# A change to a kernel

A Trainium2 kernel in Tile. Each change is traced through the code before it is run; then its result is given, and at the end why.

## The inputs

From the reference program:

~~~python
D_MODEL = 1024
BATCH = 1
SEQ = 512
DEPTH = 1
CHUNK = 64
D_CONV = 512
CONV_WIDTH = 31
N_HEADS = 8
HEAD_DIM = 64
D_ATTN = N_HEADS * HEAD_DIM
D_MIX = D_CONV + D_ATTN
Q_BLOCK = 128
D_FF = 2816
EPS = 1e-6
N_IN = 2 * D_CONV + 3 * D_ATTN + N_HEADS
kernel_name = "hybrid_conv_fox_macaron_block"
_drawn_inputs = setup_inputs
def setup_inputs(seed: int = 0) -> dict:
    key = jax.random.key(seed)
    ks = jax.random.split(key, 24)
    f32 = jnp.float32
    def nrm(k, shape, scale):
        return jax.random.normal(k, shape, f32) * scale
    def gain(k, shape):
        return 1.0 + 0.05 * jax.random.normal(k, shape, f32)
    L = DEPTH
    return {
        "x": jax.random.normal(ks[0], (BATCH, SEQ, D_MODEL), f32),
        "ffn1_norm": gain(ks[1], (L, D_MODEL)),
        "ffn1_w13": nrm(ks[2], (L, D_MODEL, 2 * D_FF), D_MODEL ** -0.5),
        "ffn1_w2": nrm(ks[3], (L, D_FF, D_MODEL), D_FF ** -0.5),
        "mix_norm": gain(ks[4], (L, D_MODEL)),
        "w_in": nrm(ks[5], (L, D_MODEL, N_IN), D_MODEL ** -0.5),
        "conv_w": nrm(ks[6], (L, CONV_WIDTH, D_CONV), CONV_WIDTH ** -0.5),
        "conv_b": nrm(ks[7], (L, D_CONV), 0.02),
        "conv_ln_g": gain(ks[8], (L, D_CONV)),
        "conv_ln_b": nrm(ks[9], (L, D_CONV), 0.02),
        "forget_b": jax.random.uniform(ks[10], (L, N_HEADS), f32, minval=1.0, maxval=4.0),
        "out_norm_conv": gain(ks[11], (L, D_CONV)),
        "out_norm_attn": gain(ks[12], (L, D_ATTN)),
        "w_out": nrm(ks[13], (L, D_MIX, D_MODEL), D_MIX ** -0.5),
        "ffn2_norm": gain(ks[14], (L, D_MODEL)),
        "ffn2_w13": nrm(ks[15], (L, D_MODEL, 2 * D_FF), D_MODEL ** -0.5),
        "ffn2_w2": nrm(ks[16], (L, D_FF, D_MODEL), D_FF ** -0.5),
        "final_norm": gain(ks[17], (D_MODEL,)),
    }
def setup_inputs(seed=0):
    import zlib
    import numpy as np
    out = dict(_drawn_inputs(seed))
    spreads = {}
    factors = {'conv_b': 2.867, 'conv_ln_b': 5.665, 'ffn2_norm': 3.948}
    for name, (base, spread) in spreads.items():
        noise = np.random.default_rng([zlib.crc32(name.encode()), seed]).standard_normal(out[name].shape)
        drawn = base * np.exp(spread * noise) if base else spread * noise
        out[name] = __import__('jax').numpy.asarray(drawn.astype(out[name].dtype))
    for name, factor in factors.items():
        out[name] = (out[name] * factor).astype(out[name].dtype)
    return out
~~~

## The kernel

This version passes the check below. Parts that the changes do not touch are left out, as marked.

~~~python
from contextlib import ExitStack, contextmanager
import numpy as np
import concourse.bass as bass
import concourse.tile as tile
from concourse import mybir
from concourse._compat import with_exitstack
F32 = mybir.dt.float32
F32R = mybir.dt.float32r
BF16 = mybir.dt.bfloat16
AF = mybir.ActivationFunctionType
ALU = mybir.AluOpType
AX = mybir.AxisListType
P = 128
T = 512
D = 1024
KD = D // P
FF = 2816
NJ = FF // P
HALF = NJ // 2
GROUPS = (tuple(range(8)), tuple(range(11, 19)), (8, 9, 10, 19, 20, 21))
TH = T // 2
DC = 512
NC = DC // P
TAPS = 31
U = 576
H = 8
HD = 64
NT = T // P
VC = 260
EPS = 1e-6
BIG = 1e30
ORDER = "c0 c1 c2 v c3 a0 a1 n a2 a3 w0 w1 w2 w3"
EARLY = 2
PIECE = 2
WARM = 10
DVE_CONV = (1, 3)
STACK = (2, 3)
STORES = ((0, 3), (3, 6), (6, 8))
LAST = ((0, 2), (2, 5), (5, 8))
SPLIT_TILES = 3
LOADS, SPLITS, MISC, PT = 3, 2, 1, 1
BUFS = {"ew": 3, "sm": 4, "sq": 2, "pT": 4}
SEM = {"V": 0.05, "S": 0.05, "G": 0.05, "PE": 0.2, "Q": 2.0}
SAME = {"V": 0.03, "S": 0.02, "G": 0.06, "PE": 0.0, "Q": 0.0}
OVERLAP = {"V": 0.08, "S": 0.1, "G": 0.0, "PE": 0.0, "Q": 0.0}
TILED, UNTILED = 0.1, 0.17
PENALTY = 40.0
URGENT_IN, URGENT_STATS, URGENT_V, URGENT_LF, URGENT_LN, URGENT_END = 20.0, 200.0, 200.0, 200.0, 200.0, 200.0
URGENT_Q, URGENT_OUT, URGENT, URGENT_X = 3.0, 3.0, 80.0, 50.0
G_FFN1, G_MIX, G_FFN2, G_FINAL, G_OC, G_OA, G_LNG, G_LNB, G_CB = 0, 8, 16, 24, 32, 36, 40, 44, 48
G_CW = 52
G_FB = G_CW + NC * TAPS
N_G = G_FB + H
def f32(ap):
    return ap.bitcast(F32)
class View:
    _bytes = np.empty(0, np.uint8)
    def __init__(self, buf, steps, at):
        self.buf, self.steps, self.at = buf, steps, at
    def __getitem__(self, key):
        return View(self.buf, self.steps + [lambda ap: ap[key]], self.at[key])
    def bitcast(self, dt):
        return View(self.buf, self.steps + [lambda ap: ap.bitcast(dt)], self.at)
    def split2(self):
        return View(self.buf, self.steps + [lambda ap: ap.rearrange("p (a b) -> p a b", a=2)],
                    self.at.reshape(self.at.shape[0], 2, -1))
    def over(self, n):
        return View(self.buf, self.steps + [lambda ap: ap.unsqueeze(1).to_broadcast([P, n, ap.shape[-1]])],
                    self.at)
    def columns(self, n):
        return View(self.buf, self.steps + [lambda ap: ap.to_broadcast([P, n])], self.at)
    def spread(self, n):
        return View(self.buf, self.steps + [lambda ap: ap.to_broadcast([n, T])], self.at)
    def ap(self):
        if self.buf.tile is None:
            self.buf.tile = self.buf.make()
        ap = self.buf.tile[:]
        for step in self.steps:
            ap = step(ap)
        return ap
    def region(self):
        row = self.buf.row
        p0, f0 = divmod(self.at.__array_interface__["data"][0] - self.buf.base, row)
        p1, f1 = p0 + self.at.shape[0], f0 + 1
        for n, st in zip(self.at.shape[1:], self.at.strides[1:]):
            f1 += (n - 1) * st
        return p0, p1, f0, f1
    @property
    def n(self):
        return self.at[0].size
class Buf:
    def __init__(self, make, dt, slots):
        self.make, self.dt, self.slots, self.tile = make, dt, slots, None
        self.uses, self.left, self.psum = [], 0, False
class Slots:
    def __init__(self, n):
        self.free, self.queue = [0.0] * n, []
class Op:
    def __init__(self, engine):
        self.engine, self.emits, self.cost, self.table = engine, [], 0.0, None
        self.before, self.after, self.bufs = {}, [], []
        self.rank, self.waits, self.start, self.end, self.follows = 0.0, 0, 0.0, None, None
        self.port, self.tiled, self.late, self.bytes = 0.0, 1.0, 0.0, 0
class Plan:
    SEM, SWITCH = 0.15, 1.3
    def __init__(self, tc):
        self.tc, self.ops, self.tags, self.joined, self.urgency, self.psum = tc, [], {}, None, 0.0, None
    def tile(self, pool, shape, dt, tag, name, bufs=1):
        slots = self.tags.setdefault((id(pool), tag), Slots(bufs))
        buf = Buf(lambda: pool.tile(shape, dt, tag=tag, name=name, bufs=bufs), dt, slots)
        slots.queue.append(buf)
        buf.psum = pool is self.psum
        size = int(np.prod(shape))
        if View._bytes.size < size:
            View._bytes = np.empty(size, np.uint8)
        at = View._bytes[:size].reshape(shape)
        buf.base, buf.row = at.__array_interface__["data"][0], size // shape[0]
        buf.keep = at
        return View(buf, [], at)
    def engine(self, name, target):
        return Engine(self, name, target)
    @contextmanager
    def urgent(self, by):
        before, self.urgency = self.urgency, by if self.urgency == 0.0 else self.urgency
        yield
        self.urgency = before
    def join(self, engine, follows=None):
        self.joined = None
        if engine is not None:
            self.joined = Op(engine)
            self.joined.follows = follows
        return self.joined
    def record(self, engine, target, method, args, kwargs):
        op = self.joined
        if op is None:
            op = Op(engine)
        if not op.emits:
            self.ops.append(op)
            op.rank = op.urgent = self.urgency
        out = kwargs.get("out", args[0] if args else None)
        writes = [out, kwargs.get("accum_out")]
        if method == "tensor_tensor_reduce":
            writes.append(args[-1])
        writes = [w for w in writes if isinstance(w, View)]
        reads = [v for v in list(args) + list(kwargs.values())
                 if isinstance(v, View) and not any(v is w for w in writes)]
        for views, is_write in ((reads, False), (writes, True)):
            for v in views:
                p0, p1, f0, f1 = v.region()
                kept = []
                for use in v.buf.uses:
                    o, w, a0, a1, b0, b1, at = use
                    if ((is_write or w) and a0 < p1 and p0 < a1 and b0 < f1 and f0 < b1
                            and np.shares_memory(at, v.at)):
                        if o is not op:
                            op.before[id(o)] = o
                        if is_write and p0 <= a0 and a1 <= p1 and f0 <= b0 and b1 <= f1:
                            continue
                    kept.append(use)
                kept.append((op, is_write, p0, p1, f0, f1, v.at))
                v.buf.uses = kept
                if v.buf not in op.bufs:
                    op.bufs.append(v.buf)
        cost, table = self.price(op, engine, method, args, kwargs, out)
        op.cost += cost
        op.table = table or op.table
        def emit():
            real = [a.ap() if isinstance(a, View) else a for a in args]
            kw = {k: a.ap() if isinstance(a, View) else a for k, a in kwargs.items()}
            ins = getattr(target, method)(*real, **kw)
            self.tc.stamp_issue_order_token(ins.ins, engine)
        op.emits.append(emit)
    def price(self, op, engine, method, args, kwargs, out):
        n = out.n if isinstance(out, View) else 512
        if engine == "PE":
            if method != "matmul":
                return n * 0.00084, None
            part = args[1].at[0].size / P
            if args[1].buf.dt != F32:
                return 0.0133 + n / 2400.0, None
            if part > 0.5:
                return 2 * max(0.02 + n * 0.00069, 0.1), None
            op.tiled = part
            return (0.13 if part > 0.3 else 0.084) * max(n, 64) / P, None
        if method == "dma_start" and engine != "Q":
            return 0.1, None
        psum = any(isinstance(v, View) and v.buf.psum for v in list(args) + list(kwargs.values()))
        if engine == "S":
            cost = (0.143 if psum else 0.2) + n * 0.00083
            if method == "copy":
                return cost, None
            if isinstance(kwargs.get("scale"), View) or isinstance(kwargs.get("bias"), View):
                cost += 0.09
            if "accum_out" in kwargs:
                op.late = 0.1
            return cost, None if args[2] in (AF.Copy, AF.Square, AF.Identity) else args[2]
        if engine == "G":
            op.port = 1.0
            return 0.1 + n * (0.00233 if method.startswith("tensor_") else 0.0008), None
        if engine == "Q":
            op.bytes += n * 4 * P
            return 0.4, None
        if method == "tensor_tensor_scan":
            return 0.06 + n * 0.0022, None
        if method == "reciprocal":
            return 0.15 + n * 0.0062, None
        if method in ("tensor_copy", "tensor_scalar") and not psum:
            return 0.15 + n * 0.0006, None
        if not psum:
            op.port = 1.0
        if method == "scalar_tensor_tensor":
            return 0.15 + n * 0.00118, None
        return 0.15 + n * 0.00105, None
    def schedule(self):
        ops = self.ops
        for i, op in enumerate(ops):
            op.index = i
            for o in op.before.values():
                o.after.append(op)
            op.waits = len(op.before)
            for b in op.bufs:
                b.left += 1
        for op in reversed(ops):
            op.rank += op.cost + max((o.rank - o.urgent + (self.SEM if o.engine != op.engine else 0.0)
                                     for o in op.after), default=0.0)
        for op in ops:
            if op.follows is not None:
                op.rank = op.follows.rank
        engines = sorted({op.engine for op in ops})
        clock = dict.fromkeys(engines, 0.0)
        port = {"V": 0.0, "G": 0.0}
        tiled, bus = 1.0, 0.0
        ready = {e: [] for e in engines}
        table = None
        held = set()
        for op in ops:
            if not op.waits:
                ready[op.engine].append(op)
        order = []
        def earliest(op):
            t = 0.0
            for o in op.before.values():
                t = max(t, o.end + (SAME if o.engine == op.engine else SEM)[o.engine])
            for b in op.bufs:
                if id(b) not in held:
                    if b.slots.queue[0] is not b or not b.slots.free:
                        return None
                    t = max(t, min(b.slots.free))
            return t
        while len(order) < len(ops):
            best = None
            for e in engines:
                pick = None
                for op in ready[e]:
                    t = earliest(op)
                    if t is None:
                        continue
                    t = max(t, clock[e])
                    rank = op.rank
                    if op.table is not None and op.table != table:
                        rank -= PENALTY
                    key = (t, -rank, op.index)
                    if pick is None or key < pick[0]:
                        pick = (key, t, op)
                if pick and (best is None or pick[1] < best[1]):
                    best = pick
            _, t, op = best
            e = op.engine
            ready[e].remove(op)
            cost = op.cost
            if op.table is not None and op.table != table:
                table = op.table
                cost += self.SWITCH
            if e == "PE" and op.tiled != tiled:
                cost += TILED if tiled == 1.0 else UNTILED
                tiled = op.tiled
            if op.port:
                cost += max(0.0, port["G" if e == "V" else "V"] - t)
            op.start, op.end = t, t + cost + op.late
            clock[e] = t + cost - (0.0 if op.late else OVERLAP[e])
            if op.port:
                port[e] = t + cost - (0.1 if e == "G" else 0.0)
            if e == "Q":
                bus = op.end = max(bus, t) + op.bytes / 330e3
            order.append(op)
            for b in op.bufs:
                if id(b) not in held:
                    held.add(id(b))
                    b.slots.queue.pop(0)
                    b.slots.free.remove(min(b.slots.free))
                b.left -= 1
                if b.left == 0:
                    b.slots.free.append(max(u[0].end for u in b.uses if u[0].end is not None) + self.SEM)
            for o in op.after:
                o.waits -= 1
                if o.waits == 0:
                    ready[o.engine].append(o)
        return order
    def run(self):
        order = self.schedule()
        for op in order:
            for emit in op.emits:
                emit()
class Engine:
    def __init__(self, plan, name, target):
        self.plan, self.name, self.target = plan, name, target
    def __getattr__(self, method):
        return lambda *args, **kwargs: self.plan.record(self.name, self.target, method, args, kwargs)
@with_exitstack
def block_kernel(ctx: ExitStack, tc, x_d, w13a, w2a, wag, wvf, wqk, wo, w13b, w2b, par_d, out_d):
    nc = tc.nc
    plan = Plan(tc)
    V, S, PE = plan.engine("V", nc.vector), plan.engine("S", nc.scalar), plan.engine("PE", nc.tensor)
    G, Q = plan.engine("G", nc.gpsimd), plan.engine("Q", nc.sync)
    sb = ctx.enter_context(tc.tile_pool(name="sb", bufs=1))
    pp = ctx.enter_context(tc.tile_pool(name="pp", bufs=1, space=bass.MemoryType.PSUM))
    plan.psum = pp
    dr = ctx.enter_context(tc.tile_pool(name="dr", bufs=1, space=bass.MemoryType.DRAM))
    def tile_(shape, tag, name, bufs=1, dt=F32):
        return plan.tile(sb, shape, dt, tag, name, bufs)
    def bank(tag, name, bufs=1):
        return plan.tile(pp, [P, T], F32, tag, name, bufs)
    def product_bank(name):
        return bank("mm", name, 3)
    def slot(n, name, dt=F32):
        return tile_([P, T], f"r{n}", name, 1, dt)
    par = tile_([P, N_G], "par", "par")
    with plan.urgent(7000.0):
        S.dma_start(out=par[:, :G_MIX], in_=par_d[:, :G_MIX])
    Q.dma_start(out=par[:, G_MIX:], in_=par_d[:, G_MIX:])
    x_all = tile_([P, KD, T], "x", "x")
    xs = [x_all[:, k] for k in range(KD)]
    ones = tile_([P, P], "ones", "ones")
    G.memset(ones, 1.0)
    warm = bank("cv", "warm")
    for i in range(WARM):
        PE.matmul(warm[:, :P], ones, ones, start=True, stop=True)
    mean = tile_([P, 32], "mean", "mean")
    G.memset(mean, 1.0 / DC)
    eps = tile_([P, 1], "eps", "eps")
    G.memset(eps, EPS)
    scrap = tile_([P, 57], "scrap", "scrap")[:, :1]
    with plan.urgent(6000.0):
        S.activation(scrap, eps, AF.Sqrt)
    ident = tile_([P, P], "ident", "ident")
    G.affine_select(out=ident, in_=ones, pattern=[[-1, P]], compare_op=ALU.is_equal, fill=0.0,
                    base=0, channel_multiplier=1)
    ident16 = tile_([P, P], "ident16", "ident16", 1, BF16)
    G.affine_select(out=ident16, in_=ones, pattern=[[-1, P]], compare_op=ALU.is_equal, fill=0.0,
                    base=0, channel_multiplier=1)
    sel = tile_([P, NT, P], "sel", "sel")
    G.memset(sel, 0.0)
    mask16 = tile_([P, P], "mask16", "mask16", 1, BF16)
    G.affine_select(out=mask16, in_=sel[:, 0], pattern=[[-1, P]], compare_op=ALU.is_ge, fill=BIG,
                    base=0, channel_multiplier=1)
    for g in range(NT):
        G.memset(sel[32 * g:32 * g + 1, g], 1.0)
    def down(w2, js, d):
        pieces = []
        for j in js:
            half, k = divmod(j, HALF)
            if pieces and pieces[-1][1] == KD * half + d and pieces[-1][3] == k:
                pieces[-1][3] = k + 1
            else:
                pieces.append([w2, KD * half + d, k, k + 1])
        return pieces
    units = []
    for w13, w2 in ((w13a, w2a), (w13b, w2b)):
        for g in range(len(GROUPS) + 1):
            for i, j in enumerate(GROUPS[g] if g < len(GROUPS) else [None] * (KD // 2)):
                if j is not None:
                    units += [([(w13, 2 * j + n, 0, KD)], P) for n in range(2)]
                if g and i < KD // 2:
                    units += [(down(w2, GROUPS[g - 1], d), P) for d in (2 * i, 2 * i + 1)]
        if w13 is w13a:
            for piece in ORDER.split():
                n = int(piece[1:] or 0)
                units += {"c": [([(wag, 2 * n + i, 0, KD)], P) for i in range(2)],
                          "v": [([(wvf, i, 0, KD // 2)], VC) for i in range(4)],
                          "a": [([(wqk, 2 * n + i, 0, KD)], P) for i in range(2)],
                          "n": [], "w": [([(wo, 2 * n + i, 0, KD)], P) for i in range(2)]}[piece[0]]
    taken = [0]
    def wide(shape, *args):
        c = shape[2]
        return tile_([P, shape[1], c + -c % 16], *args)[:, :, :c]
    def load(pieces, c, raw, a=0):
        for src, idx, k0, k1 in pieces:
            Q.dma_start(out=raw[:, a:a + k1 - k0, :c],
                        in_=src[idx].rearrange("p (k c) -> p k c", c=c)[:, k0:k1])
            a += k1 - k0
    def raw_unit():
        i = taken[0]
        taken[0] += 1
        pieces, c = units[i]
        raw = wide([P, sum(p[3] - p[2] for p in pieces), c], "raw", f"raw{i}", LOADS)
        load(pieces, c, raw)
        return raw
    def cast(hi, lo, raw):
        S.copy(hi, raw)
        V.tensor_sub(lo, raw, f32(hi))
        return hi, lo
    def unit(raw=None):
        raw = raw or raw_unit()
        shape, n = list(raw.at.shape), taken[0]
        hi = wide(shape, "whi", f"whi{n}", SPLITS, F32R)
        lo = wide(shape, "wlo", f"wlo{n}", SPLITS, F32R)
        return cast(hi, lo, raw)
    def load_and_split(i, raw, hi, lo, a, b):
        (src, idx, _, _), = units[i][0]
        load([(src, idx, a, b)], P, raw, a)
        cast(hi[:, a:b], lo[:, a:b], raw[:, a:b])
    xh = [tile_([P, T], f"xh{k}", f"xh{k}", 1, F32R) for k in range(KD)]
    xl = [tile_([P, T], f"xl{k}", f"xl{k}", 1, F32R) for k in range(KD)]
    def split(hi, lo, src, gain):
        S.activation(hi, src, AF.Copy, scale=gain)
        V.scalar_tensor_tensor(lo, src, gain, f32(hi), ALU.mult, ALU.subtract)
    def split_x(k, g):
        split(xh[k], xl[k], xs[k], par[:, g + k:g + k + 1])
    class Stats:
        def __init__(self, name, n, tag="sq", tokens=T, place=("misc", MISC)):
            self.name, self.n, self.i, self.tag = name, n, 0, tag
            self.acc, self.ps, self.first, self.wait = None, None, True, []
            self.w, self.place = tokens // NT, place
        def square(self, src, engine=S):
            sq = tile_([P, T], self.tag, f"sq_{self.name}{self.i}", BUFS[self.tag])[:, :NT * self.w]
            with plan.urgent(URGENT_STATS):
                if engine is S:
                    S.activation(sq, src, AF.Square)
                else:
                    engine.tensor_tensor(sq, src, src, ALU.mult)
            self.i += 1
            return sq
        def add(self, src, engine=V):
            if self.acc is None:
                self.acc = tile_([P, T], "ssq", f"ssq_{self.name}", 2)
                S.activation(self.acc, src, AF.Square)
            else:
                sq = self.square(src)
                with plan.urgent(URGENT_STATS):
                    engine.tensor_add(self.acc, self.acc, sq)
        def sum(self, pieces, last, weight=None):
            w = self.w
            if self.ps is None:
                self.ps = bank(self.place[0], f"ssq_{self.name}", self.place[1])
            with plan.urgent(URGENT_STATS):
                plan.join("PE")
                for n, piece in enumerate(pieces):
                    for g in range(NT):
                        PE.matmul(self.ps[32 * g:32 * (g + 1), :w], (ones if weight is None else weight)[:, :32],
                                  piece[:, g * w:(g + 1) * w], start=self.first,
                                  stop=last and n == len(pieces) - 1)
                    self.first = False
                plan.join(None)
        def pair(self, piece, last, weight=None):
            self.wait.append(piece)
            if len(self.wait) == 2 or last:
                self.sum(self.wait, last, weight)
                self.wait = []
        def spread(self, c):
            w = self.w
            pb = bank(self.place[0], f"rb_{self.name}", self.place[1])[:, :NT * w]
            plan.join("PE")
            for g in range(NT):
                PE.matmul(pb[:, g * w:(g + 1) * w], sel[:, g], c, start=True, stop=True)
            plan.join(None)
            return pb
        def rstd(self, keep=True):
            if self.acc is not None:
                self.sum([self.acc] + self.wait, True)
            w = self.w
            with plan.urgent(URGENT_STATS):
                c = self.compact = tile_([P, P], "rc", f"rc_{self.name}", 2)[:, :w]
                S.activation(c, self.ps[:, :w], AF.Sqrt, bias=eps, scale=1.0 / self.n)
# ... lines 474 to 481 left out
    def in_turn(step):
        for o in stream:
            step.before[id(o)] = o
# ... lines 485 to 516 left out
    def seven(name, d, hidden):
# ... lines 518 to 523 left out
        def form(what, tag, raw):
            t = (tile_([P, 2, n, P], tag, f"{name}{what}{d}", 1, F32R) if what == "A22" else
                 None)
            h, l = (t[:, 0], t[:, 1]) if t is not None else \
                (tile_(shape, tag[m], f"{name}{what}{m}{d}", 1, F32R) for m in range(2))
            w[what] = cast(h, l, raw)
# ... lines 530 to 539 left out
        def seventh(ps, a, b):
            parts = [h[b] for h in hidden]
            product(ps, w[a], [p[0] for p in parts], [p[1] for p in parts])
# ... lines 543 to 547 left out
        seventh(p1, "A11", "B11")
        with plan.urgent(URGENT_X):
            S.copy(sums[:, t1], p1)
        seventh(p24[:, t1], "A12", "B21")
        seventh(p6, "S2", "T2")
        with plan.urgent(URGENT_X):
            V.tensor_add(sums[:, t2], p6, sums[:, t1])
        seventh(p73[:, t1], "S3", "T3")
        seventh(p5[:, t1], "S1", "T1")
        with plan.urgent(URGENT_X):
            V.tensor_add(u3, p5[:, t1], sums[:, t2])
            V.scalar_tensor_tensor(x1, sums.split2(), 0.5, x1, ALU.mult, ALU.add)
            V.scalar_tensor_tensor(x2, u3.over(2), 0.5, x2, ALU.mult, ALU.add)
            V.scalar_tensor_tensor(x1[:, 1], p73[:, t1], 0.5, x1[:, 1], ALU.mult, ALU.add)
        seventh(p24[:, t2], "A22", "T4")
        with plan.urgent(URGENT_X):
            V.scalar_tensor_tensor(x1, p24.split2(), 0.5, x1, ALU.mult, ALU.add)
        seventh(p73[:, t2], "S4", "B22")
        with plan.urgent(URGENT_X):
            V.scalar_tensor_tensor(x2[:, 1], p73[:, t1], 0.5, x2[:, 1], ALU.mult, ALU.add)
            V.scalar_tensor_tensor(x2[:, 0], p73[:, t2], 0.5, x2[:, 0], ALU.mult, ALU.add)
    def ffn(name, stats, g_next):
        state = {"rstd": None}
        def hidden_tile(j, out):
            pg, pu = (bank("s", f"{name}{n}{j}", 2) if name == "f1" and j == 1
                      else product_bank(f"{name}{n}{j}") for n in "gu")
            product(pg, unit(), xh, xl)
            if state["rstd"] is None:
                state["rstd"] = stats.rstd()
            gn, un = (tile_([P, T], "ew", f"{name}{n}{j}", BUFS["ew"]) for n in ("gn", "un"))
            V.tensor_mul(gn, pg, state["rstd"])
            S.activation(gn, gn, AF.Silu)
            product(pu, unit(), xh, xl)
            V.tensor_mul(un, pu, state["rstd"])
            V.tensor_mul(out, un, gn)
# ... lines 583 to 586 left out
            def place(what):
                i = used[0]
                used[0] += 1
                if i < 22:
                    return slot(i, f"{name}{g}{what}{i}", F32R)
                return tile_([P, T], ("tap", "k", "ck")[i % 3], f"{name}{g}{what}{i}", 2, F32R)
# ... lines 593 to 599 left out
                if before is not None and i < KD // 2:
                    seven(name, 2 * i, before)
                if before is None or i >= KD // 2 - 1:
                    for j, u, m in held:
                        if last and g_next is None:
                            if keep is None:
                                keep = slot(12, "keep").split2()
                            if j in js[:2]:
                                S.copy(keep[:, m], u[:, m, t2])
                            whole.append((keep if j in js[:2] else u[:, :, t2], m))
                        hidden.append(cast(place("ah"), place("al"), u[:, m]) if last else
                                      blocks(f"{name}{j}", u, place))
                    held = []
        nstats = Stats(f"{name}n", D)
        ah, al = ([h[n] for h in hidden] for n in range(2))
        first = KD if g_next is not None else KD - SPLIT_TILES
        for d in range(first):
            po = product_bank(f"{name}o{d}")
            product(po, unit(), ah, al)
            V.scalar_tensor_tensor(xs[d], po, 0.5, xs[d], ALU.mult, ALU.add)
            if g_next is not None:
                split_x(d, g_next)
            if d < KD - 1:
                nstats.add(xs[d])
                if g_next is None:
                    S.activation(xs[d], xs[d], AF.Copy, scale=par[:, G_FINAL + d:G_FINAL + d + 1])
            else:
                nstats.wait = [nstats.square(xs[d])]
        if g_next is not None:
            return nstats
        acc = nstats.acc
        S.activation(scrap, acc[:, 0:1], AF.Sqrt)
        raw = [raw_unit() for d in range(first, KD)]
        ws = [cast(*held, r) for held, r in zip(
            [(v[:, 0], v[:, 1]) for v in [tile_([P, 2, len(ah), P], "vt", "wsplit", 1, F32R)]], raw[:1])]
        ws += [unit(r) for r in raw[1:]]
        def update(d, ts, po):
            with plan.urgent(URGENT_END):
                V.scalar_tensor_tensor(xs[d][:, ts], po, 0.5, xs[d][:, ts], ALU.mult, ALU.add)
                if behind and ts.stop - ts.start == P:
                    plan.ops[-1].before[id(behind[0])] = behind[0]
                sq = tile_([P, T], "sq", f"sq_out{d}", BUFS["sq"])[:, :ts.stop - ts.start]
                S.activation(sq, xs[d][:, ts], AF.Square)
            if d < KD - 1:
                with plan.urgent(URGENT_STATS):
                    V.tensor_add(acc[:, ts], acc[:, ts], sq)
                    behind[:] = [plan.ops[-1]]
            with plan.urgent(URGENT_END - 50.0):
                S.activation(xs[d][:, ts], xs[d][:, ts], AF.Copy, scale=par[:, G_FINAL + d:G_FINAL + d + 1])
            return sq
        def scales(name, ts, sq, banks):
            n = (ts.stop - ts.start) // P
            with plan.urgent(URGENT_END):
                ps = bank(*banks[0])
                if n > 1:
                    plan.join("PE")
                for q in range(n):
                    at = slice(ts.start + q * P, ts.start + (q + 1) * P)
                    PE.matmul(ps[:, q:q + 1], acc[:, at], ones[:, :1], start=True, stop=False)
                    if ts.stop == T:
                        in_turn(plan.ops[-1])
                        plan.ops[-1].before[id(summed[0])] = summed[0]
                    PE.matmul(ps[:, q:q + 1], sq[:, q * P:(q + 1) * P], ones[:, :1], start=False, stop=True)
                summed[:] = [plan.ops[-1]]
                plan.join(None)
                c = tile_([P, half // P], "rcol", f"rc_{name}")[:, :n]
                S.activation(c, ps[:, :n], AF.Sqrt, bias=eps, scale=1.0 / D)
                V.reciprocal(c, c)
                if ts.stop == T:
                    waiting[0].before[id(plan.ops[-1])] = plan.ops[-1]
                r = bank(*banks[1])[:, :n * P]
                plan.join("PE")
                for q in range(n):
                    PE.matmul(r[:, q * P:(q + 1) * P], c[:, q:q + 1].columns(P), ident, start=True, stop=True)
                plan.join(None)
            return r
        def finish(ts, r, by, groups, queues):
            for (a, b), queue in zip(groups, queues):
                xt = x_all[:, a:b, ts]
                with plan.urgent(by - a):
                    V.tensor_mul(xt, xt, r.over(b - a))
                    waiting[:] = [plan.ops[-1]]
                with plan.urgent(2 * URGENT_END - 0.1 * ts.start):
                    queue.dma_start(out=out_d[:, a:b, ts], in_=xt)
        half = T // 2
        behind, summed, waiting = [], [], []
        t3, t4 = slice(half, half + P), slice(half + P, T)
        for d, w in zip(range(first, KD), ws):
            po = product_bank(f"{name}o{d}_0")[:, :half]
            product(po, w, [a[:, t1] for a in ah], [a[:, t1] for a in al])
            sq = update(d, t1, po)
        r = scales("out0", t1, sq, (("cv", "ssq_out0"), ("misc", "rb_out0", MISC)))
        finish(t1, r, URGENT_END - 50.0, STORES, (Q, Q, Q))
        for d, w in zip(range(first, KD - 1), ws):
            po = product_bank(f"{name}o{d}_1")[:, :half]
            product(po, w, [a[:, t2] for a in ah], [a[:, t2] for a in al])
            update(d, t2, po)
        for n, ts in enumerate((t3, t4)):
            po = product_bank(f"{name}o{KD - 1}_{n + 1}")[:, :P]
            head = None
            for k, (u, m) in enumerate(whole):
                step = plan.join("PE", head)
                if head is None:
                    head = step
                    in_turn(step)
                PE.matmul(po, raw[-1][:, k], u[:, m, ts.start - half:ts.stop - half], start=k == 0,
                          stop=k == len(whole) - 1)
                plan.join(None)
                if ts is t4 and k == 4:
                    step.before[id(summed[0])] = summed[0]
            stream[:] = [step]
            sq = update(KD - 1, ts, po)
            r = scales(f"out{n + 1}", ts, sq, ((("s", "ssq_out1", 2), ("pt", "rb_out1", PT)),
                                               (("s", "ssq_out2", 2), ("cv", "rb_out2")))[n])
            finish(ts, r, URGENT_END - 25.0 * (1 - n), (STORES, LAST)[n], ((Q, Q, Q), (Q, S, Q))[n])
    st = Stats("in", D)
    early = []
    for i in range(EARLY):
        early.append([tile_([P, KD, P], "raw", f"raw{i}", LOADS)]
                     + [tile_([P, KD, P], f"w{n}", f"w{n}{i}", SPLITS, F32R) for n in ("hi", "lo")])
    for k in range(KD):
        if k % PIECE == 0:
            for i in range(EARLY):
                with plan.urgent(5000.0 - 100 * k - 10 * i):
                    load_and_split(i, *early[i], k, k + PIECE)
        if k < 0:
            with plan.urgent(7000.0 - 100 * k):
                S.dma_start(out=xs[k], in_=x_d[:, k, :])
        with plan.urgent(4950.0 - 100 * k):
            if k >= 0:
                Q.dma_start(out=xs[k], in_=x_d[:, k, :])
            at_split = len(plan.ops)
            split_x(k, G_FFN1)
    ready = [e[1:] for e in early]
    raw = tile_([P, KD, P], "raw", f"raw{EARLY}", LOADS)
    w = tile_([P, 2, KD, P], "vt", f"w{EARLY}", 1, F32R)
    load_and_split(EARLY, raw, w[:, 0], w[:, 1], 0, KD)
    ready.append([w[:, 0], w[:, 1]])
    taken[0] = EARLY + 1
    last_split = plan.ops[at_split]
    for k in range(KD):
        first = len(plan.ops)
        with plan.urgent(URGENT_IN):
            st.add(xs[k])
        plan.ops[first].before[id(last_split)] = last_split
    later_unit = unit
    def unit(raw=None):
        return ready.pop(0) if ready else later_unit(raw)
    st = ffn("f1", st, G_MIX)
    one = slot(20, "one")
    G.memset(one, 1.0)
    conv = {}
    mix = {}
    def conv_tile(i):
        pg, pa = product_bank(f"pg{i}"), product_bank(f"pa{i}")
        product(pg, unit(), xh, xl)
        if not mix:
            mix["rstd"] = st.rstd()
        rstd = mix["rstd"]
        gn, an = tile_([P, T], "ew", f"gn{i}", BUFS["ew"]), tile_([P, T], "ew", f"an{i}", BUFS["ew"])
        V.tensor_mul(gn, pg, rstd)
        S.activation(gn, gn, AF.Sigmoid)
        product(pa, unit(), xh, xl)
        V.tensor_mul(an, pa, rstd)
        u = tile_([P, U], f"u{i}", f"u{i}")[:, :TAPS - 1 + T]
        G.memset(u[:, :TAPS - 1], 0.0)
        V.tensor_mul(u[:, TAPS - 1:], an, gn)
        acc = slot(16 + i, f"acc{i}")
        a = bank("cv", f"conv{i}") if i in DVE_CONV else acc
        for j in range(TAPS):
            w = par[:, G_CW + i * TAPS + j:G_CW + i * TAPS + j + 1]
            bias = par[:, G_CB + i:G_CB + i + 1]
            if i in DVE_CONV and j == 0:
                V.tensor_scalar(a, u[:, 0:T], w, bias, ALU.mult, ALU.add)
            elif i in DVE_CONV:
                V.scalar_tensor_tensor(a, u[:, j:j + T], w, a, ALU.mult, ALU.add)
            elif j == 0:
                S.activation(a, u[:, 0:T], AF.Identity, scale=w, bias=bias)
            else:
                t = tile_([P, T], "tap", f"tap{i}_{j}", 2)
                S.activation(t, u[:, j:j + T], AF.Copy, scale=w)
                G.tensor_add(a, a, t)
        if a is not acc:
            S.copy(acc, a)
        plan.urgency = 0.0
        conv[i] = acc
    vt = tile_([P, NT, H * HD], "vt", "vt")
    zf = tile_([P, NT, H], "zf", "zf")
    cum = []
    def values():
        plan.urgency = URGENT_V
        pr = bank("misc", "pr", MISC)
        PE.transpose(pr[:, :P], st.compact, ident)
        rcol = tile_([P, NT], "rcol", "rcol")
        V.tensor_copy(rcol, pr[:, 0:P:32])
        plan.urgency = 0.0
        for c in range(2):
            pv = [product_bank(f"pv{c}_{t}") if t < 2 else bank("s", f"pv{c}_{t}", 2) for t in range(NT)]
            for kh in range(2):
                hi, lo = unit()
                for t in range(NT):
                    ts_ = slice(t * P, (t + 1) * P)
                    o = pv[t][:, :VC]
                    head = None
                    for k in range(KD // 2):
                        kk = kh * (KD // 2) + k
                        step = plan.join("PE", head)
                        if head is None:
                            head = step
                            in_turn(step)
                        PE.matmul(o, xh[kk][:, ts_], hi[:, k], start=kk == 0, stop=False)
                        PE.matmul(o, xh[kk][:, ts_], lo[:, k], start=False, stop=False)
                        PE.matmul(o, xl[kk][:, ts_], hi[:, k], start=False, stop=kk == KD - 1)
                        plan.join(None)
                    stream[:] = [step]
            plan.urgency = URGENT_V
            for t in range(NT):
                rc = rcol[:, t:t + 1]
                S.activation(vt[:, t, 4 * HD * c:4 * HD * (c + 1)], pv[t][:, :4 * HD], AF.Copy, scale=rc)
                V.scalar_tensor_tensor(zf[:, t, 4 * c:4 * c + 4], pv[t][:, 4 * HD:VC], rc,
                                       par[:, G_FB + 4 * c:G_FB + 4 * c + 4], ALU.mult, ALU.add)
            plan.urgency = 0.0
        plan.urgency = URGENT_LF
        lf, e1, e2, e3 = (tile_([P, NT, H], n, n) for n in ("lf", "e1", "e2", "e3"))
        ps = plan.tile(pp, [P, 16, NT, H], F32, "pt", "e", PT)
        p1, p2, p3, p4 = (ps[:, n] for n in range(4))
        V.scalar_tensor_tensor(e1, zf, -1.0, zf, ALU.mult, ALU.min)
        S.activation(p1, e1, AF.Sigmoid)
        chain = plan.join("V")
        chain.cost += 16 * 0.035
        V.tensor_scalar(p2, p1, -1.0, 2.0, ALU.mult, ALU.add)
        V.reciprocal(e2, p2)
        V.tensor_mul(p3, p1, e2)
        V.tensor_mul(e1, p1, e2)
        V.tensor_mul(p4, p3, e1)
        V.tensor_scalar(e3, p4, 1.0 / 17.0, None, ALU.mult)
        for n in (15, 13, 11, 9, 7, 5, 3):
            V.scalar_tensor_tensor(e3, e3, 1.0 / n, p4, ALU.add, ALU.mult)
        V.scalar_tensor_tensor(e3, e3, 1.0, p3, ALU.add, ALU.mult)
        V.tensor_scalar(p2, zf, 0.0, None, ALU.min)
        V.scalar_tensor_tensor(lf, e3, -2.0, p2, ALU.mult, ALU.add)
        plan.join(None)
        plan.urgency = 0.0
        return lf
    def gates(lf):
        plan.urgency = URGENT_LF
        pc = bank("misc", "pc", MISC)
        step = plan.join("PE")
        for o in stream:
            step.before[id(o)] = o
        for t in range(NT):
            PE.transpose(pc[:H, t * P:(t + 1) * P], lf[:, t], ident)
        plan.join(None)
        cs = slot(21, "cum")
        V.tensor_tensor_scan(cs[:H], one[:H], pc[:H], 0.0, ALU.mult, ALU.add)
        rows = plan.tile(dr, [H, T], F32, "cum", "cumd")
        with plan.urgent(500.0):
            Q.dma_start(out=rows, in_=cs[:H])
        cum.append(rows)
        plan.urgency = 0.0
    yh, yl = [None] * 8, [None] * 8
    attn_stats = Stats("attn", DC, "sm")
    def attention(i):
        rstd = mix["rstd"]
        plan.urgency = URGENT_Q
# ... lines 865 to 899 left out
        plan.urgency = URGENT
        ck = []
        for b in range(2):
            h = 2 * i + b
            ck.append(tile_([P, T], "ck", f"ck{h}", 2))
            with plan.urgent(500.0):
                Q.dma_start(out=ck[b], in_=cum[0][h:h + 1, :].spread(P))
        sums = tile_([P, NT, 2], "sums", f"sums{i}", 2)
        po = bank("misc", f"po{i}", MISC) if i == 0 else bank("cv", f"po{i}")
        quarters = []
        for q in range(NT):
            L = (q + 1) * P
# ... lines 912 to 957 left out
        V.tensor_mul(y, po, y)
        split(yh[4 + i], yl[4 + i], y, par[:, G_OA + i:G_OA + i + 1])
        if i < 3:
            attn_stats.add(y)
        else:
            attn_stats.wait = [attn_stats.square(y)]
        plan.urgency = 0.0
    def conv_norm():
# ... lines 966 to 977 left out
        for i in range(NC):
            V.tensor_mul(conv[i], conv[i], lr)
            S.activation(conv[i], conv[i], AF.Silu, bias=par[:, G_LNB + i:G_LNB + i + 1],
                         scale=par[:, G_LNG + i:G_LNG + i + 1])
            stats.pair(stats.square(conv[i], G), i == NC - 1)
            yh[i], yl[i] = slot(2 * i, f"yh{i}", F32R), slot(2 * i + 1, f"yl{i}", F32R)
            split(yh[i], yl[i], conv[i], par[:, G_OC + i:G_OC + i + 1])
        return stats.rstd()
    def w_out(part, d, w, r):
        ps = product_bank(f"wo{part}{d}")
        product(ps, [o[:, 4 * (d % 2):4 * (d % 2) + 4] for o in w], yh[4 * part:4 * part + 4],
                yl[4 * part:4 * part + 4])
        plan.urgency = URGENT_OUT
        t = tile_([P, T], "ew", f"t{part}{d}", BUFS["ew"])
        V.tensor_mul(t, ps, r)
        V.tensor_add(xs[d], xs[d], t)
        plan.urgency = 0.0
        if part == 1:
            split_x(d, G_FFN2)
            st2.pair(st2.square(xs[d]), d == KD - 1)
# ... lines 998 to 1020 left out
def kernel(x, ffn1_norm, ffn1_w13, ffn1_w2, mix_norm, w_in, conv_w, conv_b, conv_ln_g, conv_ln_b,
# ... lines 1022 to 1026 left out
    def feat(v):
        return np.asarray(v).reshape(-1, P).T
    def columns(w, k=KD):
        return c(w.reshape(k, P, -1, P).transpose(2, 1, 0, 3)).reshape(-1, P, k * P)
    def up(w):
        return columns(np.asarray(w)[0].reshape(D, 2, NJ, P).transpose(0, 2, 1, 3).reshape(D, -1))
    def down(w):
        w = np.asarray(w)[0].reshape(2, HALF * P, D)
        return c(np.concatenate([columns(w[0], HALF), columns(w[1], HALF)], 0))
    wi = np.asarray(w_in)[0]
    def pairs(a, b):
        return columns(np.stack([wi[:, a:a + 512].reshape(D, 4, P), wi[:, b:b + 512].reshape(D, 4, P)],
                                2).reshape(D, -1))
    vf = np.stack([np.concatenate([wi[:, 2048 + 256 * i:2304 + 256 * i],
                                   wi[:, 2560 + 4 * i:2564 + 4 * i]], 1) for i in range(2)], 0)
    arrays = {
# ... lines 1043 to 1047 left out
        "w13b": up(ffn2_w13), "w2b": down(ffn2_w2),
        "par_d": c(np.concatenate(
            [feat(v) for v in (ffn1_norm, mix_norm, ffn2_norm, final_norm, out_norm_conv, out_norm_attn,
                               conv_ln_g, conv_ln_b, conv_b)]
# ... lines 1052 to 1055 left out
    args = [nc.dram_tensor(n, a.shape, mybir.dt.from_np(a.dtype), kind="ExternalInput").ap()
            for n, a in arrays.items()]
    args.append(nc.dram_tensor("out_d", (P, KD, T), F32, kind="ExternalOutput").ap())
    with tile.TileContext(nc) as tc:
        block_kernel(tc, *args)
    r = run_bass_kernel_spmd(nc, [arrays], core_ids=[0])
# ... lines 1062 to 1064 left out
~~~

## The check

Each version is built for the chip and then run in the instruction-level simulator with its race detector on. The run must end, and the outputs must be finite and agree with the reference within bounds. A version can fail by a data race, a semaphore race, a deadlock, NaN or inf, wrong values, a read of memory that it has not written, or a refusal by the build. The simulator fills memory that was never written with NaN and refuses most reads of bytes that still belong to an earlier tile. Tile gives a tile its slot at its first write; tiles of one tag take their slots in the order in which the code first writes them, while other ready work may be reordered; a deadlock over slots is found when the kernel is built. The race detector takes semaphore waits and drains, with what follows from them, as order. Queue order serves between TensorE's matmuls and transposes, except in the row-tile case below; on another engine it does not order a compute instruction's write after an earlier compute instruction's read, whatever the distance. It also counts as data races, when nothing orders them, two engines on one PSUM bank and 32-partition quadrant, reads included; two matmuls from different row tiles of one tiling mode into one bank and quadrant; and two Pool instructions in which different Q7 cores both read or both write the same 16 partitions, the cores being counted from each operand's start partition. A wait on an engine's compute instruction covers its earlier compute instructions. Most reads of SBUF or PSUM bytes last written under another tensor's name are refused, padding included.

## Change 1, to the kernel above

~~~diff
--- before.py
+++ after.py
@@ -183,6 +183,9 @@
             op.tiled = part
             return (0.13 if part > 0.3 else 0.084) * max(n, 64) / P, None
         if method == "dma_start" and engine != "Q":
+            if isinstance(out, View):
+                op.bytes += n * 4 * P
+                return 0.4, None
             return 0.1, None
         psum = any(isinstance(v, View) and v.buf.psum for v in list(args) + list(kwargs.values()))
         if engine == "S":
@@ -280,8 +283,10 @@
             clock[e] = t + cost - (0.0 if op.late else OVERLAP[e])
             if op.port:
                 port[e] = t + cost - (0.1 if e == "G" else 0.0)
-            if e == "Q":
+            if op.bytes:
                 bus = op.end = max(bus, t) + op.bytes / 330e3
+                if e != "Q":
+                    op.end += SEM["Q"]
             order.append(op)
             for b in op.bufs:
                 if id(b) not in held:
@@ -326,7 +331,7 @@
         return tile_([P, T], f"r{n}", name, 1, dt)
     par = tile_([P, N_G], "par", "par")
     with plan.urgent(7000.0):
-        S.dma_start(out=par[:, :G_MIX], in_=par_d[:, :G_MIX])
+        Q.dma_start(out=par[:, :G_MIX], in_=par_d[:, :G_MIX])
     Q.dma_start(out=par[:, G_MIX:], in_=par_d[:, G_MIX:])
     x_all = tile_([P, KD, T], "x", "x")
     xs = [x_all[:, k] for k in range(KD)]
@@ -722,11 +727,11 @@
             for i in range(EARLY):
                 with plan.urgent(5000.0 - 100 * k - 10 * i):
                     load_and_split(i, *early[i], k, k + PIECE)
-        if k < 0:
-            with plan.urgent(7000.0 - 100 * k):
+        if k < 3:
+            with plan.urgent(6500.0 - 100 * k):
                 S.dma_start(out=xs[k], in_=x_d[:, k, :])
         with plan.urgent(4950.0 - 100 * k):
-            if k >= 0:
+            if k >= 3:
                 Q.dma_start(out=xs[k], in_=x_d[:, k, :])
             at_split = len(plan.ops)
             split_x(k, G_FFN1)
~~~

### Trace

1. The diff, hunk by hunk.
 - `price`: a `dma_start` outside Q whose `out` is a View now adds `n * 4 * P` to `op.bytes` and costs 0.4 instead of 0.1.
 - `schedule`: the bus time applies to any op with `op.bytes`. Such an op off Q gets 2.0 added to `op.end`.
 - `par[:, :G_MIX]`, 8 columns, moves from the S queue to the Q queue.
 - The `x` loop: slices 0 to 2 of `x_all` load on S at urgency 6500 − 100k, and slices 3 to 7 stay on Q. Tag "x" has one slot.
 - No pool tag, shape, PSUM bank or arithmetic call is altered. Semaphores are all Tile's own.

2. Price hunk. Which ops take the new branch? `out = kwargs.get("out", ...)`. For `S.dma_start(out=xs[k], ...)` it is a View of [P, 512], so n = 512, bytes = 512·4·128 = 262,144 and cost is 0.4.
 The other S DMA among the printed lines is the last store, `queue.dma_start(out=out_d[:, a:b, ts], in_=xt)` with `(Q, S, Q)`. There `out_d` is a plain access pattern, so it returns 0.1 as before and bytes stays 0.
 Can `op` lack `bytes`? `Op.__init__` sets `self.bytes` to 0. This closes.

3. Schedule hunk. Is any Q op now skipped by `if op.bytes:`? A Q op reaches `op.bytes += n * 4 * P` with n at least 1 for a View, or 512 otherwise. It is therefore never zero, and the old rule still covers every Q op.
 For the S loads, `bus = op.end = max(bus, t) + 262144/330e3`, about 0.79, and then `op.end += SEM["Q"]` adds 2.0. `SEM` is the module dictionary at that point. The class's `self.SEM` is separate and is used only through `self`. `bus` keeps the value without the 2.0, since a float is immutable.
 Trips: x0 at t = 0 shares the bus with the first Q op, x1 comes at 0.4 − 0.1 = 0.3, and x2 at 0.6. These numbers steer emission order only; no wait on the chip is derived from them.

4. Could a different model order emit an op before its producer? An op enters `ready` only when `o.waits == 0`, and waits counts `op.before`, built in `record` from overlapping regions. Any emitted order is therefore a topological order of the data accesses. Tile then builds its semaphores from that emitted sequence.
 `op.end` for predecessors is always set, because they were scheduled first. This closes.

5. Could the new times make the planner find no candidate, so that `_, t, op = best` unpacks None? Slots are granted per tag in creation order: `if b.slots.queue[0] is not b or not b.slots.free`.
 Take the first unscheduled op in program order. All ops before it are scheduled, so earlier tiles whose first use precedes it are held or freed just as in a sequential run. Where creation order matches first-use order and a slot of the tag is free, that op is eligible whatever the times.
 One kind of exception is edges against program order. In `finish`/`scales`, `waiting[0].before[...]` makes an earlier multiply wait for a later reciprocal, at the very tail. The multiply of the first half takes no new slot (`xt` is `x_all`). It does read `r` in tag "misc", which stays held until then. The later `scales` calls take "s", "pt" and "cv", so they do not need that bank.
 The cycle does not close on "misc". In the printed lines, feasibility does not hinge on start-up times.

6. Slot reuse on the chip. A slot returns to the plan when `b.left == 0`, after every recorded use has been emitted. The next owner's first write therefore comes later in emitted order than all old reads.
 `raw0`, `raw1`, `raw2` use LOADS = 3 slots. Their order is forced by `queue[0]`, and raw3's first load must follow raw0's last use. Moving `par` or `x` does not alter that. This closes for deadlock over slots as well.

7. The `par` hunk. Who writes the columns read by the first splits? `split_x(k, G_FFN1)` reads `par[:, g + k:g + k + 1]`, columns 0 to 7. `Q.dma_start(out=par[:, :G_MIX], ...)` writes exactly 0 to 7, and the second Q load writes 8 to N_G.
 The regions are disjoint, and one tile carries one name. The Trainium skill's DMA page says two DMAs on one queue are not ordered in completion, so a reader of columns 0 to 7 needs a wait that shows that DMA complete. `record` makes the edge, and Tile sees the same read and write and emits the wait. No queue order is relied on.

8. The x hunk: first, a middle and last trip.
 - k = 0: raw loads for both early units, then `k < 3` records `S.dma_start(out=xs[0], in_=x_d[:, 0, :])`. `k >= 3` is false, and `split_x(0)` follows.
 - k = 2: S loads slice 2.
 - k = 3: only Q loads.
 - k = 7: only Q loads, and `at_split` is the index of the split's activation.
 Every k from 0 to 7 is loaded exactly once, so no slice is left as NaN.
 `at_split = len(plan.ops)` stands after any Q load, so `last_split` is still k = 7's `S.activation`.

9. Legality of the S load. Destination and source are both [P, 512] in F32, one DRAM and one SBUF, with no cast. The skill's DMA page lists ACT as an HWDGE issuer of plain copies. There are 128 partitions with one contiguous 2 KiB run each, so k = 16 engines and a handful of descriptors per engine, far under 65,535.

10. Is the read of `xs[0]` by ScalarE after its own queue's DMA ordered? `S.activation(hi, src, AF.Copy, scale=gain)` stands behind the DMA on the same engine, and issue is not completion.
 Tile tracks the DMA as its own processor, separate from the engine. The activation and V's `scalar_tensor_tensor` therefore each wait for its semaphore. The plan also delays the read to `op.end`, but that is only a preference.
 Does the ACT queue stall before the load? The three DMAs read only DRAM and write a fresh tile, so they wait for no data and no slot. The scrap `Sqrt` waits on `eps` from Pool, which needs nothing from S. No cycle arises.

11. Two queues write `x_all` together: slices 0–2 occupy bytes 0 to 6143 of each partition and slices 3–7 bytes 6144 to 16383. They are disjoint, so there is no write-write race. Later in-place updates of `xs[d]` come after reads recorded in `uses`.

12. Does a changed order disturb PSUM accumulation? Writes into overlapping PSUM regions are chained by `record`. Groups sharing one bank, such as `p24[:, t1]` and `p24[:, t2]`, depend on `product`, which is partly left out. `values` shows the form: `in_turn(step)`, `stream[:] = [step]`. This ordering is by edges, not by times.
 `Stats.sum` joins its matmuls, and its four column slices write four different quadrants. Bank conflicts across engines are Tile's to serialize. The attention lines are partly left out and untouched.

13. Weighing. No fault was met. The riskiest new access is ScalarE's read of `xs[0]` behind a DMA issued on its own queue. It is closed by the dependency on `S.dma_start(out=xs[k], ...)`, which Tile turns into a completion wait. What remains is a reordered schedule meeting something in lines left out; every printed ordering is structural. The forecast is a pass.

Verdict before the run: it passes the check (chance of passing: 92 in 100).

### Result

The version passed the check.

## Why change 1 passed

A near version read memory that it had not written, or went out of bounds:

~~~text
RuntimeError: Attempt to read data for sbuf tensor xh0_121 (id: 20) accessed memory that's uninitialized
~~~

From that version to this one:

~~~diff
--- before.py
+++ after.py
@@ -731,6 +731,6 @@
             with plan.urgent(6500.0 - 100 * k):
                 S.dma_start(out=xs[k], in_=x_d[:, k, :])
-        else:
-            with plan.urgent(4950.0 - 100 * k):
+        with plan.urgent(4950.0 - 100 * k):
+            if k >= 3:
                 Q.dma_start(out=xs[k], in_=x_d[:, k, :])
             at_split = len(plan.ops)
~~~

The riskiest spot is the loop over `k`, where the load now splits into two paths while `xh[k]` and `xl[k]` must still be written for all eight `k`. In the passing version `with plan.urgent(4950.0 - 100 * k):` runs on every trip, and only the Q load sits under `if k >= 3:`. `at_split = len(plan.ops)` and `split_x(k, G_FFN1)` follow outside that test, so `split_x` writes `xh0` to `xh7` and the matching `xl` tiles. For `k` = 0, 1 and 2 the S load supplies `xs[k]` and the split waits on it through the recorded edge.

In the near version the same block hung from `else:`, so for `k` = 0, 1 and 2 only the S load ran. `xh[0]` to `xh[2]` and `xl[0]` to `xl[2]` then had no write in this loop. The message names `xh0_121` as uninitialized, which fits the first of these. It does not name the reader, likely the first FFN product, `product(pg, unit(), xh, xl)`, whose body is left out.

The rule comes from the check and the message: most reads of memory never written are refused, as this one of `xh0` was. The new prices and `op.end` values only reorder emission; the data edges still come from `record`.

On a chip. No chip run of this version is shown, and a pass in the simulator leaves that open.

The trace in hindsight. Step 8 decided it, with "`split_x(0)` follows" under `k < 3`; it counted the loads of `x` for all eight `k` but did not count the splits that write `xh` and `xl`, where the near version broke.

Step 5 is false in "The multiply of the first half" and "It does read `r` in tag "misc"": when `ts.stop == T`, `waiting[0]` is the last multiply of the `t3` call, whose `r` is in tag "pt". The last `scales` takes "s" and "cv", so no cycle follows.

Step 6 is false in "raw3's first load must follow raw0's last use": the plan takes `min(b.slots.free)`, so any one of the three released slots serves.

Step 12 rested partly on left-out `product` and attention lines; the pass settles that doubt for the simulator.

To carry over. When a load in a loop is split between two queues by index, count for every index both the load and each later write in the loop body, and check by indentation that the derived tiles are still written on both paths.
